# A change to a kernel

A Trainium2 kernel in raw Bass. Each change is traced through the code before it is run; then its result is given, and at the end why.

## The inputs

From the reference program:

~~~python
D_MODEL = 1024
BATCH = 1
SEQ = 512
DEPTH = 2
N_MIXERS = 3
HEAD_DIM = 64
DIFF_HEADS = D_MODEL // (2 * HEAD_DIM)
ATTN_QBLOCK = 128
DIL_HEADS = D_MODEL // HEAD_DIM
DIL_PATTERNS = ((128, 1), (512, 4), (2048, 16))
DIL_QBLOCK = 64
RWKV_HEADS = D_MODEL // HEAD_DIM
DECAY_LORA = 64
AAA_LORA = 64
GATE_LORA = 128
MEM_LEN = 256
XATT_HEADS = 4
D_FF = 2816
CONV_WIDTH = 3
ALPHA = (2 * DEPTH) ** 0.25
BETA = (8 * DEPTH) ** -0.25
LN_EPS = 1e-5
GN_EPS = 64e-5
NEG_INF = -1e30
N_A = len(range(0, DEPTH, N_MIXERS))
N_B = len(range(1, DEPTH, N_MIXERS))
N_C = len(range(2, DEPTH, N_MIXERS))
DEPTH_2 = 1
CHUNK = 64
GLA_HEADS = 4
GLA_DK = 64
GLA_DV = 128
GLA_GATE_RANK = 16
GLA_TAU = 16.0
ATT_HEADS = 8
ATT_DH = 64
IDX_HEADS = 8
IDX_DH = 32
TOPK_MAX = 256
Q_BLOCK = CHUNK
REL_BUCKETS = 32
REL_MAX_DIST = 128
N_GROUPS = 4
EXPERTS_PER_GROUP = 8
N_EXPERTS = N_GROUPS * EXPERTS_PER_GROUP
EXPERT_TOPK = 2
D_EXPERT = 128
EPS = 1e-6
GLA_QK_W = GLA_HEADS * GLA_DK
def setup_inputs(seed=0):
    out = dict(first_inputs(seed))
    for name, value in second_inputs(seed + 1).items():
        if name != "x":
            out[name + "_2"] = value
    return out
def setup_inputs(seed=0):
    import zlib
    import numpy as np
    out = dict(_drawn_inputs(seed))
    spreads = {}
    factors = {'diff_lambda': 5.7,
     'diff_subln': 3.174,
     'ffn_conv_b': 3.189,
     'g_gla_2': 10.674,
     'g_q_2': 8.0,
     'g_k_2': 8.0,
     'b_rg_2': 26.809,
     'b_re_2': 17.576,
     'rel_bias_2': 4.168,
     'g_ffn_2': 2.86}
    for name, (base, spread) in spreads.items():
        noise = np.random.default_rng([zlib.crc32(name.encode()), seed]).standard_normal(out[name].shape)
        drawn = base * np.exp(spread * noise) if base else spread * noise
        out[name] = jnp.asarray(drawn.astype(out[name].dtype))
    for name, factor in factors.items():
        out[name] = (out[name] * factor).astype(out[name].dtype)
    return out
~~~

## The kernel

This version passes the check below. Parts that the changes do not touch are left out, as marked.

~~~python
import math
from contextlib import ExitStack
import numpy as np
import concourse.bass as bass
from concourse import mybir
F32 = mybir.dt.float32
F32R = mybir.dt.float32r
ALU = mybir.AluOpType
ACT = mybir.ActivationFunctionType
AX_X = mybir.AxisListType.X
P = 128
T = 512
TT = T // P
D = 1024
KC = D // P
M = 256
LAYERS = 2
ALPHA = (2 * LAYERS) ** 0.25
UC = 256
HIDDEN_PARTS = (8, 8, 6)
FF = 2816
# ... lines 22 to 27 left out
EXPERTS, PART_EXPERTS, GROUPS, PER_GROUP = 32, 8, 4, 8
# ... lines 29 to 37 left out
R_LNG, R_LNB, R_GMIX, R_GFFN, R_SUBLN, R_GGLA, R_GQ, R_GK = 0, 48, 96, 104, 112, 113, 114, 115
R_CONVB = 66
class Lin:
    def __init__(self, base, step=0, reg=None):
        self.base, self.step, self.reg = base, step, reg
    def __add__(self, k):
        return Lin(self.base + k, self.step, self.reg)
    def __mul__(self, k):
        return Lin(self.base * k, self.step * k, self.reg)
    def half(self):
        assert self.step % 2 == 0
        return Lin(self.base // 2, self.step // 2, self.reg)
    @property
    def v(self):
        return self.base if self.reg is None or self.step == 0 else self.reg * self.step + self.base
    def at(self):
        return slice(self.base, self.base + 1) if self.reg is None or self.step == 0 else bass.ds(self.v, 1)
def tables():
# ... lines 56 to 63 left out
    const = np.concatenate([eye, half, np.full((P, P), 1 / D, f), np.full((P, P), 1 / P, f), later, rep,
# ... lines 65 to 82 left out
def program(nc, a, out):
    with ExitStack() as ctx:
        base = (nc.sbuf_base + 31) // 32 * 32
        def at(name, kb, shape, dt=F32):
            return nc.alloc_sbuf_tensor_at(name, shape, dt, offset=base + int(kb * 1024))
        def sem(name):
            return ctx.enter_context(nc.semaphore(name))
        LAG = 3
        X = at("X", 0, [P, KC, T])
        xh = at("xh", 16, [P, KC, T], F32R)
        xl = at("xl", 32, [P, KC, T], F32R)
# ... lines 94 to 96 left out
        const = at("const", 96, [P, 7, P])
        ident, half_mean, mean_d, mean_p, later, rep32, idx8 = (const[:, n, :] for n in range(7))
        par = at("par", 99.5, [P, 3, P])
# ... lines 100 to 105 left out
        acc_s = at("acc_s", 203.75, [P, 1, T])
        acc_q = at("acc_q", 205.75, [P, T])
# ... lines 108 to 118 stand in the diff
        d_v = at("d_v", A0 + 16, [P, 2, TT, UC])
        d_bias = at("d_bias", A0 + 24, [P, ZW])
# ... lines 121 to 128 left out
        l_v = at("l_v", A0 + 24, [P, 2, 3, TT, UC])
        l_bias = at("l_bias", A0 + 48, [P, DILW])
# ... lines 131 to 137 stand in the diff
        x_v = at("x_v", A0 + 32, [P, 2, D])
        x_q = at("x_q", A0, [P, KC, T])
        x_pt = at("x_pt", A0 + 40, [P, 8, T])
        x_e = at("x_e", A0 + 16, [P, 2, 4 * M])
# ... lines 142 to 165 left out
        m_tmp = at("m_tmp", A0 + 18, [P, 2, TT, GROUPS, PER_GROUP])
        m_e = at("m_e", A0 + 19, [P, 5, TT, PER_GROUP])
# ... lines 168 to 174 stand in the diff
        s_e = at("s_e", A0 + 53, [P, LAG + 1, T])
        s_pt = at("s_pt", A0, [P, 2, T])
# ... lines 177 to 184 left out
        ps = ctx.enter_context(nc.psum_tensor("ps", [P, 8, T], F32))
        flat = ps[:, :, :].rearrange("p b n -> p (b n)")
        scratch = nc.dram_tensor("cw_scratch", [EXPERTS, T], F32).ap()
        zscratch = nc.dram_tensor("z_scratch", [8, 1024], F32).ap()
# ... lines 189 to 210 left out
        UNITS = 239
        raw_in = [sem("raw_in0"), sem("raw_in1")]
# ... lines 213 to 221 stand in the diff
        xh_ready, xl_ready = sem("xh_ready"), sem("xl_ready")
        scaled, sq_done, acc_s_done, acc_q_done = sem("scaled"), sem("sq_done"), sem("acc_s_done"), sem("acc_q_done")
        stat_mm, ln_act, ln_dve = sem("stat_mm"), sem("ln_act"), sem("ln_dve")
        cent, nrm, z_ready = sem("cent"), sem("nrm"), sem("z_ready")
        dbias_in = sem("dbias_in")
        d_qk, d_scored, d_negm, d_exp, d_rec, d_mix = (sem("d_" + n) for n in ("qk", "scored", "negm", "exp", "rec", "mix"))
        d_half, d_tr, d_ptr, d_pv, d_osb, d_st, d_ln, d_on, d_z = (
            sem("d_" + n) for n in ("half", "tr", "ptr", "pv", "osb", "st", "ln", "on", "z"))
        ah_ready, al_ready = sem("ah_ready"), sem("al_ready")
# ... lines 231 to 237 stand in the diff
            sem(n) for n in ("sm_done", "wi_tr", "wi_s", "i_qk", "i_relu", "i_acc", "i_max", "i_cut",
                             "i_mask", "i_edge"))
        wa_in, g_z, g_abs, g_la, g_lat, g_tot, g_ex, g_kd, g_u, g_state, g_o, g_sq, g_st_mm, g_ln, g_n, g_y, \
            g_hh, g_ll = (sem(n) for n in ("wa_in", "g_z", "g_abs", "g_la", "g_lat", "g_tot", "g_ex", "g_kd", "g_u",
                                           "g_state", "g_o", "g_sq", "g_st_mm", "g_ln", "g_n", "g_y", "g_hh",
                                           "g_ll"))
        q_sq, q_mm, q_ln, q_n = (sem("q_" + n) for n in ("sq", "mm", "ln", "n"))
        sz_in = [sem("sz_in0"), sem("sz_in1")]
        s_bm, s_qk, s_scored, s_negm, s_exp, s_rec, s_mix, s_tr, s_ptr, s_pv, s_hh, s_ll = (
            sem("s_" + n) for n in ("bm", "qk", "scored", "negm", "exp", "rec", "mix", "tr", "ptr", "pv", "hh", "ll"))
        b_sum = sem("b_sum")
        rt_cp = sem("rt_cp")
        rb_in, r_step, r_act, cw_tr, cw_cp, cw_out = (sem(n) for n in ("rb_in", "r_step", "r_act", "cw_tr", "cw_cp",
# ... lines 251 to 257 stand in the diff
        MIXED = 7
        def dil_units(pg, j):
# ... lines 260 to 283 left out
        def emptied(eng, u):
            eng.wait_ge(drained[slot_of(u)], (u.half() * 2 + 2).v)
# ... lines 286 to 301 left out
        def _(sp):
# ... lines 303 to 308 left out
            def square(u, w, col, k0=0, kcs=KC):
                w3 = w.rearrange("(k p) n -> p k n", p=P)
                h = kcs // 2
                cols = bass.ds(col, UC)
                load(u, (lambda s: raw[:, s, 0:h, :], w3[:, k0:k0 + h, cols]),
                     (lambda s: raw[:, s, h:kcs, :], w3[:, k0 + h:k0 + kcs, cols]))
            def pair(u, w, c0, c1):
# ... lines 316 to 343 stand in the diff
                square(Lin(u), qkv, u // 3 * UC + u % 3 * D)
            sp.dma_start(d_bias[:], a["diff_bias"]).then_inc(dbias_in, 16)
            for u in range(2, 12):
                diff_unit(u)
            def after_attention(layer, w_o):
# ... lines 349 to 355 stand in the diff
                over(sp, U_MEM[layer], 8, lambda u, k: square(u, kv, (k * UC).v))
                over(sp, U_MQ[layer], 4, lambda u, k: square(u, a["xatt_w_q"][layer], (k * UC).v))
                over(sp, U_MO[layer], 4, lambda u, k: square(u, a["xatt_w_o"][layer], (k * UC).v))
                u0, f0 = U_FF[layer], 0
                for n in HIDDEN_PARTS:
                    win = a["ffn_w_in"][layer]
                    over(sp, u0, n, lambda u, k: pair(u, win, ((k + f0) * P).v, ((k + f0) * P + FF).v))
                    wout = a["ffn_w_out"][layer]
                    over(sp, u0 + n, 4, lambda u, k: square(u, wout, (k * UC).v, k0=f0, kcs=n))
                    u0, f0 = u0 + n + 4, f0 + n
            after_attention(0, a["diff_w_o"][0])
            sp.wait_ge(zs_out, 16)
            for h in range(8):
                sp.dma_start(zcopies[h:h + 1, :, :], zscratch[h:h + 1, :].unsqueeze(1).to_broadcast([1, P, 1024])
# ... lines 370 to 391 left out
            sp.wait_ge(xh_ready, KC * 6 + 1)
# ... lines 393 to 440 left out
            for part in range(EXPERTS // PART_EXPERTS):
# ... lines 442 to 445 left out
                if part == 0:
                    expert_weights(Lin(u0), Lin(0))
                    expert_weights(Lin(u0 + 1), Lin(1))
                    sp.wait_ge(xh_ready, KC * 8 + 1)
# ... lines 450 to 458 left out
                    over(sp, u0, PART_EXPERTS, expert)
                h = PART_EXPERTS // 2
# ... lines 461 to 470 stand in the diff
            def low(u, n=UC):
                s = slot_of(u)
                pool.wait_ge(hi_done, (u + 1).v)
                pool.tensor_tensor(wl[:, s, :, 0:n], raw[:, s, :, 0:n], wh[:, s, :, 0:n].bitcast(F32), ALU.subtract
# ... lines 475 to 498 left out
        def _(act):
            def high(u, n=UC):
                s = slot_of(u)
                if u.step == 0 and u.base >= UNITS:
                    return
                act.wait_ge(raw_in[s], (u.half() * 32 + 32).v)
                if u.base >= 2:
                    act.wait_ge(chunk_done, (u * 2 + -2).v)
                act.activation(wh[:, s, :, 0:n], raw[:, s, :, 0:n], ACT.Copy).then_inc(hi_done, 1)
# ... lines 508 to 511 left out
            def copy_half(u, j, dst, func=ACT.Copy, scale=1.0):
                done(u, j)
                act.activation(dst(j), bank(j), func, scale=scale).then_inc(drained[slot_of(u)], 1)
            def copy_out(u, dst, func=ACT.Copy, scale=1.0):
# ... lines 516 to 539 stand in the diff
                          scale=1.0 if role else 1 / DIFF_SLOPES[2 * g + j])
            def diff_exp(n):
# ... lines 542 to 548 left out
            def diff_copy(n):
# ... lines 550 to 553 left out
                act.activation(d_pt[:, h % 2, :, i * P:(i + 1) * P],
                               ps[:, 6 + n % 2].rearrange("p (k q) -> p k q", k=TT), ACT.Copy).then_inc(d_ptr, 1)
            def diff_head(h, stage):
                if stage == 0:
# ... lines 558 to 560 left out
                    act.activation(d_o[:], ps[:, 2], ACT.Copy).then_inc(d_osb, 1)
# ... lines 562 to 569 left out
                else:
                    act.wait_ge(d_on, h + 1)
                    act.activation(ps[:, 3], t2[:, 0], ACT.Copy, scale=subln8).then_inc(d_z, 1)
                    act.wait_ge(d_z, h + 1)
                    act.activation(ah[:, h], ps[:, 3], ACT.Copy).then_inc(ah_ready, 1)
            def diff_step(n):
                if n < DIFF_ITEMS:
                    diff_exp(n)
                    for u, role, q in diff_units(n):
                        if q == 1 and role < 2:
                            diff_store(u, role, 0)
                        if q == 3:
                            done(u, 1)
                            high(u + 2)
                            if role < 2:
                                diff_store(u, role, 1)
# ... lines 586 to 590 left out
            act.wait_ge(xl_ready, KC)
            for u in range(3):
                if u < 2:
                    diff_store(Lin(u), u, 0)
                done(Lin(u), 1)
# ... lines 596 to 602 stand in the diff
                    copy_half(u, 0, lambda j: l_q[:, pg % 2, p], scale=inv_slope[:, pg:pg + 1])
                    done(u, 1)
                    high(u + 2)
                    copy_half(u, 1, lambda j: l_k[:, pg % 2, p])
                else:
                    done(u, 1)
                    high(u + 2)
# ... lines 610 to 615 left out
            def dil_copy(n, turn):
# ... lines 617 to 619 left out
                act.activation(l_pt[:, n % 2, turn], ps[:, 3], ACT.Copy).then_inc(l_ptr, 1)
            def dil_high(pg):
                act.wait_ge(l_pv, TT * pg + TT)
                act.activation(ah[:, pg], ps[:, 2], ACT.Copy).then_inc(l_ah, 1)
# ... lines 624 to 643 left out
            def norm(n, g_row, b_row=None, keep=False, memory=None):
# ... lines 645 to 660 left out
                for c in range(KC):
# ... lines 662 to 665 left out
                    if not keep and c >= 2:
                        act.wait_ge(xl_ready, KC * event + c - 1)
# ... lines 668 to 670 left out
                    else:
                        act.activation(by_class, as_u_j(t2[:, c % 2]), ACT.Identity,
                                       scale=par[:, 0, g_row + c:g_row + c + 1],
                                       bias=par[:, 0, b_row + c:b_row + c + 1]).then_inc(z_ready, 1)
# ... lines 675 to 679 left out
                    else:
                        act.activation(xh[:, c], z, ACT.Copy).then_inc(xh_ready, 1)
# ... lines 682 to 686 left out
            def square_one(u, k, n, j):
                c = k * 2 + j
                act.wait_ge(drained[slot_of(u)], (u.half() * 2 + (j + 1)).v)
                act.wait_ge(acc_q_done, (c + KC * min(n, 6)).v)
                act.activation(t2[:, j:j + 1], X[:, c.at(), :], ACT.Square).then_inc(sq_done, 1)
            def residual(u0, n):
                def body(u, k):
                    square_one(u, k, n, 0)
                    done(u, 1)
                    high(u + 2)
# ... lines 697 to 701 left out
                high(Lin(u0 + 5))
            def skip(u, k):
                done(u, 1)
# ... lines 705 to 712 stand in the diff
                u0 = U_WO[layer]
                for k in range(2):
                    square_one(Lin(u0 + k), Lin(k), n, 0)
                    done(Lin(u0 + k), 1)
                    high(Lin(u0 + k + 2))
# ... lines 718 to 721 left out
                high(Lin(u0 + 4))
# ... lines 723 to 725 left out
                high(Lin(u0 + 5))
                u0 = U_MEM[layer]
                def memory_unit(k):
                    u = Lin(u0 + k)
                    if k < 4:
                        done(u, 0)
                        act.activation(x_k[:, 2 * k], bank(0)[:, 0:M], ACT.Copy).then_inc(drained[slot_of(u)], 1)
                    done(u, 1)
                    high(u + 2)
                    if k < 4:
                        act.activation(x_k[:, 2 * k + 1], bank(1)[:, 0:M], ACT.Copy).then_inc(drained[slot_of(u)], 1)
# ... lines 737 to 739 left out
                def queries(u, k):
                    for j in range(2):
# ... lines 742 to 744 left out
                        act.activation(x_q[:, (k * 2 + j).at(), :], ps[:, j:j + 1],
                                       ACT.Copy).then_inc(drained[slot_of(u)], 1)
# ... lines 747 to 765 left out
                for c in range(KC):
                    act.wait_ge(x_pv, KC * layer + c + 1)
                    act.activation(ah[:, c], ps[:, 4 + c % 4], ACT.Copy).then_inc(x_ah, 1)
# ... lines 769 to 771 left out
                for part, width in enumerate(HIDDEN_PARTS):
                    def hidden(u, k):
# ... lines 774 to 778 left out
                        act.wait_ge(drained[s], (u.half() * 2 + 1).v)
                        act.activation(f_g[:, b], f_c[:, b], ACT.Gelu).then_inc(f_gd, 1)
                        done(u, 1)
                        high(u + 2)
                        act.wait_ge(drained[s], (u.half() * 2 + 2).v)
                        act.activation(ah[:, k.at(), :], f_y[:, b:b + 1], ACT.Copy).then_inc(f_hh, 1)
# ... lines 785 to 789 left out
                    u0, f0 = u0 + width + 4, f0 + width
                norm(n0 + 2, R_LNG + 8 * (n0 + 2), R_LNB + 8 * (n0 + 2), keep=layer == 1)
            after_attention(0)
            act.wait_ge(xl_ready, 4 * KC)
            act.wait_ge(lbias_in, 32)
            for unit in dil_first():
                dil_project(*unit)
            for n, (pg, j) in enumerate(DIL_STEPS):
                dil_step(n, dil_units(pg, j))
            for n in range(len(DIL_STEPS) - 2, len(DIL_STEPS)):
# ... lines 800 to 803 left out
            norm(6, R_GMIX)
            def unit(u, dst, func=ACT.Copy, scale=1.0):
# ... lines 806 to 811 left out
            act.activation(sm_t[0:80, :], ps[0:80, 0, :], ACT.Copy).then_inc(sm_done, 1)
            done(Lin(U_SM), 1)
            high(Lin(U_SM + 2))
            act.activation(i_k[:], ps[:, 1], ACT.Copy).then_inc(drained[s], 1)
            act.sem_inc(drained[s], 1)
# ... lines 817 to 828 left out
            for k in range(2):
                u = Lin(U_VA + k)
                for j in range(2):
# ... lines 832 to 834 left out
                    act.activation(g_v[:, 2 * j:2 * j + 2, k * UC:(k + 1) * UC],
                                   bank(j).rearrange("p (t n) -> p t n", t=2), ACT.Copy
                                   ).then_inc(drained[slot_of(u)], 1)
# ... lines 838 to 934 left out
            def gate(u, k, dst):
                half = u.step == 0 and u.base + 2 >= U_BR
                for j in range(2):
# ... lines 938 to 940 left out
                    act.activation(dst[:, (k * 2 + j).at(), :], ps[:, j:j + 1],
                                   ACT.Sigmoid).then_inc(drained[slot_of(u)], 1)
            over(act, U_GA, 4, lambda u, k: gate(u, k, gate_a))
            over(act, U_GB, 4, lambda u, k: gate(u, k, gate_b))
            def branch(u, k, n=P):
# ... lines 946 to 948 left out
                act.activation(xh[:, k.at(), :], zz[:, k.base % 2:k.base % 2 + 1, :], ACT.Copy).then_inc(xh_ready, 1)
# ... lines 950 to 956 left out
            act.activation(rt_t[:], ps[0:36, 0, :], ACT.Copy).then_inc(rt_cp, 1)
# ... lines 958 to 963 left out
            def expert(u, e):
                s, b = slot_of(u), e.base % 2
                done(u, 0)
                act.activation(f_g[:, b], bank(0), ACT.Silu).then_inc(drained[s], 1)
# ... lines 968 to 970 left out
                act.activation(ah[:, Lin(e.base % 8, e.step, e.reg).at(), :], f_y[:, b:b + 1], ACT.Copy).then_inc(m_hh, 1)
            for part in range(EXPERTS // PART_EXPERTS):
                u0, e0 = U_EX + part * (PART_EXPERTS + 4), part * PART_EXPERTS
                if part == 0:
                    for k in range(2):
                        s = (u0 + k) % 2
                        done(Lin(u0 + k), 0)
                        act.activation(f_g[:, k], ps[:, 0], ACT.Silu).then_inc(drained[s], 1)
                        done(Lin(u0 + k), 1)
                        high(Lin(u0 + k + 2))
                    act.wait_ge(cw_tr, 1)
                    act.activation(m_cwt[:], ps[0:EXPERTS, 4, :], ACT.Copy).then_inc(cw_cp, 1)
                    act.wait_ge(cw_cp, 1)
                    act.dma_start(scratch, m_cwt[:]).then_inc(cw_out, 16)
                    for k in range(2):
                        act.wait_ge(m_y, k + 1)
                        act.activation(ah[:, k], f_y[:, k], ACT.Copy).then_inc(m_hh, 1)
                    over(act, u0 + 2, PART_EXPERTS - 2, lambda u, k: expert(u, k + 2), peel=0)
# ... lines 989 to 998 stand in the diff
                return ps[:, j]
            def done(u, j):
                dve.wait_ge(chunk_done, (u * 2 + (j + 1)).v)
            def own(sem_, value):
                dve.wait_ge(sem_, value.v if isinstance(value, Lin) else value)
# ... lines 1004 to 1009 stand in the diff
            own(lam_d, 2)
            for n in range(2):
                dve.reduce_sum(lam_s[:, n:n + 1], lamb[:, 2 * n, :], axis=AX_X).then_inc(lam_d, 1)
            dve.wait_ge(lam_x, 1)
# ... lines 1014 to 1022 stand in the diff
                dve.tensor_copy(d_v[:, u.base // 3 % 2, 2 * j:2 * j + 2, :], bank(j).rearrange("p (t n) -> p t n", t=2)
                                ).then_inc(drained[slot_of(u)], 1)
# ... lines 1025 to 1050 left out
            def diff_step(n):
                if n >= 9 and (n - 9) % TT == 0:
                    h = (n - 9) // TT
                    dve.wait_ge(ah_ready, h + 1)
                    dve.tensor_tensor(al[:, h], ps[:, 3], ah[:, h].bitcast(F32), ALU.subtract).then_inc(al_ready, 1)
# ... lines 1056 to 1123 left out
            def update(u, k, r=None, n=None):
# ... lines 1125 to 1128 left out
                for j in range(2):
# ... lines 1130 to 1134 left out
                    if r == 3:
                        dve.tensor_tensor(by_class(xc), by_class(xc), classes(psum), ALU.add).then_inc(drained[s], 1)
                    else:
                        dve.tensor_tensor(xc, xc, psum, ALU.add).then_inc(drained[s], 1)
                    if n is not None and c.base < KC - 1:
                        if n < 6:
                            own(drained[s], u.half() * 2 + (j + 1))
# ... lines 1142 to 1149 left out
            def norm(n, rms=False, keep=False):
                event, on_act = NORM_AT[n]
                def centre(c):
                    dve.tensor_tensor(X[:, c], X[:, c], ps[:, MEAN], ALU.subtract).then_inc(cent, 1)
# ... lines 1154 to 1163 left out
                for c in range(KC + 1):
                    if c < KC:
# ... lines 1166 to 1171 left out
                        dve.tensor_tensor(t2[:, c % 2], X[:, c], ps[:, RSTD], ALU.mult).then_inc(nrm, 1)
                    e = c - 1
                    if e >= 0 and not keep:
                        dve.wait_ge(xh_ready, KC * event + e + 1)
                        dve.tensor_tensor(xl[:, e], ps[:, 2 + e % 2], xh[:, e].bitcast(F32), ALU.subtract
                                          ).then_inc(xl_ready, 1)
            def after_attention(layer):
                n0 = 3 * layer
                u0 = U_WO[layer]
                clear_sums()
                for k in range(2):
# ... lines 1183 to 1189 stand in the diff
                norm(n0)
                for k in range(4):
                    u = Lin(U_MEM[layer] + 4 + k)
                    for j in range(2):
                        done(u, j)
                        dve.tensor_copy(x_v[:, j, k * UC:(k + 1) * UC], bank(j)[:, 0:UC]
                                        ).then_inc(drained[slot_of(u)], 1)
# ... lines 1197 to 1217 left out
                for c in range(KC):
                    dve.wait_ge(x_ah, KC * layer + c + 1)
                    dve.tensor_tensor(al[:, c], ps[:, 4 + c % 4], ah[:, c].bitcast(F32), ALU.subtract).then_inc(x_al, 1)
# ... lines 1221 to 1224 left out
                for part, width in enumerate(HIDDEN_PARTS):
                    def hidden(u, k):
# ... lines 1227 to 1234 left out
                        dve.scalar_tensor_tensor(out=f_c[:, b, 0:T - 1], in0=bank(0)[:, 1:T], scalar=w2,
                                                 in1=f_c[:, b, 0:T - 1], op0=ALU.mult, op1=ALU.add
                                                 ).then_inc(drained[s], 1)
# ... lines 1238 to 1282 left out
            for i in range(1, TT):
                w = P * (i + 1)
                row = i_m[:, i, 0:w]
# ... lines 1286 to 1330 left out
            for n in range(8):
                if n % 4 == 0:
                    dve.wait_ge(q_ln, 3 + n // 4)
                x, row = ((s_q, R_GQ), (s_k, R_GK))[n // 4]
# ... lines 1335 to 1470 left out
        def _(pe):
# ... lines 1472 to 1478 left out
            def flip(dst, src):
                return pe.transpose(dst, src, ident)
# ... lines 1481 to 1503 left out
            def rows(u, hi, lo, tiles=TT, bank=0):
# ... lines 1505 to 1507 left out
            def rows_of(u, s, t, hi, lo, halves=1, bank=0):
                j, side = (t // 2, t % 2) if halves == 1 else (t, 0)
# ... lines 1510 to 1518 left out
            def quarter(u, group, q):
# ... lines 1520 to 1522 left out
                if group is not None:
                    rows_of(u, s, q, xh, xl)
# ... lines 1525 to 1529 left out
                for kc in range(4 * (q % 2), 4 * (q % 2) + 4):
                    mm = triple(ps[:, j], wh[:, s, kc, cols], wl[:, s, kc, cols], xh[:, kc], xl[:, kc],
# ... lines 1532 to 1554 stand in the diff
                h, i, par_ = n // TT, n % TT, n // 8 % 2
                if n % 8 == 0:
                    emptied(pe, Lin(3 * (n // 8)))
                    emptied(pe, Lin(3 * (n // 8) + 1))
# ... lines 1559 to 1564 left out
            def diff_flip(n):
# ... lines 1566 to 1568 left out
                for k in range(TT):
                    tr = flip(ps[:, 6 + n % 2, k * P:(k + 1) * P], d_e[:, n % 3, k * P:(k + 1) * P])
                tr.then_inc(d_tr, 1)
# ... lines 1572 to 1587 left out
            def diff_step(n):
                if n < DIFF_ITEMS:
                    diff_scores(n)
                    for u, role, q in diff_units(n):
                        quarter(u, 0 if role == 2 else None, q)
# ... lines 1593 to 1596 left out
                    diff_flip(n - 2)
            def differential(ready):
# ... lines 1599 to 1604 stand in the diff
                j, par_ = n % TT, n // TT % 2
                cols = slice(j * P, (j + 1) * P)
# ... lines 1607 to 1618 left out
            def dil_flip(n, turn):
# ... lines 1620 to 1623 left out
                for k in range(TT):
                    hd, k0 = (turn, k) if turn < 2 else (k // 2, TT + k % 2)
                    tr = flip(ps[:, 3, k * P:(k + 1) * P], l_e(n, hd)[:, k0 * P:(k0 + 1) * P])
                tr.then_inc(l_tr, 1)
# ... lines 1628 to 1669 left out
            def stats(n):
# ... lines 1671 to 1675 left out
                pe.wait_ge(drained[last % 2], last // 2 * 2 + 2)
                pe.matmul(ps[:, MEAN], mean_d, X[:, KC - 1], start=False, stop=True).then_inc(mean_mm, 1)
                pe.wait_ge(sq_done, KC * n + KC)
                pe.matmul(ps[:, SQUARE], mean_d, t2[:, 1], start=False, stop=True).then_inc(stat_mm, 1)
            def after_attention(layer):
                n0 = 3 * layer
                u0 = U_WO[layer]
# ... lines 1683 to 1695 stand in the diff
                stats(n0)
                for k in range(4):
                    columns(Lin(U_MEM[layer] + k), mh, ml, width=M)
                for k in range(4):
                    rows(Lin(U_MEM[layer] + 4 + k), mh, ml, tiles=2)
                first = split_ready(n0 + 1)
                over(pe, U_MQ[layer], 4, lambda u, k: columns(u, xh, xl, ready=first if k.base == 0 else None))
                emptied(pe, Lin(U_MQ[layer] + 2))
                emptied(pe, Lin(U_MQ[layer] + 3))
                for i in range(TT + 2):
# ... lines 1706 to 1715 left out
                    if i >= 2:
# ... lines 1717 to 1721 left out
                        for k in range(8):
                            tr = flip(ps[:, 2 * b + k // 4, (k % 4) * P:(k % 4 + 1) * P],
                                              x_e[:, b, k * P:(k + 1) * P])
                        tr.then_inc(x_tr, 1)
# ... lines 1726 to 1764 left out
            for t in range(TT):
                tr = pe.transpose(ps[:, 4, t * 8:(t + 1) * 8], sm_t[32:40, t * P:(t + 1) * P], ident[32:40, 32:40])
            tr.then_inc(wi_tr, 1)
            pe.wait_ge(wi_s, 1)
            for m in range(8 * (TT - 1)):
                i, h = m // 8 + 1, m % 8
                rows_ = slice(32 * (h % 4), 32 * (h % 4) + 32)
# ... lines 1772 to 1840 left out
            for l in range(ITEMS + LAG + 1):
# ... lines 1842 to 1850 left out
                if LAG <= l < ITEMS + LAG:
# ... lines 1852 to 1855 left out
                    for k in range(n % TT + 1):
                        tr = flip(ps[:, 6 + n % 2, k * P:(k + 1) * P], s_e[:, n % (LAG + 1), k * P:(k + 1) * P])
                    tr.then_inc(s_tr, 1)
# ... lines 1859 to 1888 left out
            for t in range(TT):
                if t == 0:
                    free(Lin(U_RT), 1)
                tr = pe.transpose(ps[:, 1, t * 36:(t + 1) * 36], rt_t[:, t * P:(t + 1) * P],
                                  ident[0:36, 0:36])
            tr.then_inc(chunk_done, 1)
            for part in range(EXPERTS // PART_EXPERTS):
                u0, e0 = U_EX + part * (PART_EXPERTS + 4), part * PART_EXPERTS
                if part == 0:
                    columns(Lin(u0), xh, xl)
                    columns(Lin(u0 + 1), xh, xl)
                    pe.wait_ge(r_step, 30)
                    for t in range(TT):
                        tr = pe.transpose(ps[0:EXPERTS, 4, t * P:(t + 1) * P],
                                          m_cw[:, t].rearrange("p g e -> p (g e)"), ident)
                    tr.then_inc(cw_tr, 1)
                    over(pe, u0 + 2, PART_EXPERTS - 2, lambda u, k: columns(u, xh, xl), peel=0)
                else:
# ... lines 1907 to 1935 stand in the diff
~~~

## The check

Each version is built for the chip and then run in the instruction-level simulator with its race detector on. The run must end, and the outputs must be finite and agree with the reference within bounds. A version can fail by a data race, a semaphore race, a deadlock, NaN or inf, wrong values, a read of memory that it has not written, or a refusal by the build. The simulator fills memory that was never written with NaN and refuses most reads of bytes that still belong to an earlier tile.

## Change 1, to the kernel above

~~~diff
--- before.py
+++ after.py
@@ -108,11 +108,9 @@
         ah = at("ah", 114, [P, KC, T], F32R)
         al = at("al", 130, [P, KC, T], F32R)
         A0 = 146
-        xrows = at("xrows", 0, [P, TT, D])
-        prow = at("prow", A0, [P, 3, P])
-        lamb = at("lamb", A0 + 2, [P, 4, 64])
-        hot = at("hot", A0 + 4, [32, 1024])
-        relb = at("relb", A0 + 8, [32, 8])
+        lamb = at("lamb", 106, [P, 4, 64])
+        relb = at("relb", 107, [32, 8])
+        hot = at("hot", 110, [32, 1024])
         zline = at("zline", 203.75, [8, 1024])
         d_q = at("d_q", A0, [P, 2, 2, T])
         d_k = at("d_k", A0 + 8, [P, 2, 2, T])
@@ -131,7 +129,7 @@
         l_e01 = at("l_e01", 102, [P, 4, 768])
         l_e2 = at("l_e2", A0 + 52.5, [P, 2, 768])
         l_pt = at("l_pt", 0, [P, 2, 3, T])
-        mrows = at("mrows", A0, [P, 2, D])
+        memory_in = at("memory_in", A0, [P, KC, M])
         mh = at("mh", A0 + 8, [P, KC, M], F32R)
         ml = at("ml", A0 + 16, [P, KC, M], F32R)
         x_k = at("x_k", A0 + 24, [P, KC, M])
@@ -168,7 +166,6 @@
         m_g = at("m_g", A0 + 20, [P, 16, TT])
         m_oh = at("m_oh", A0 + 20.5, [P, 3, TT, GROUPS])
         m_cwt = at("m_cwt", A0 + 22, [EXPERTS, T])
-        orow = at("orow", 16, [P, TT, D])
         s_z = at("s_z", A0 + 38, [P, 2, ZW])
         s_b = at("s_b", A0 + 45, [P, 2, T])
         s_t = at("s_t", A0 + 49, [P, 2, T])
@@ -213,9 +210,11 @@
         hi_done, lo_done = sem("hi_done"), sem("lo_done")
         chunk_done = sem("chunk_done")
         drained = [sem("drained0"), sem("drained1")]
-        x_in, p_in, m_in, lam_in, z_in, zs_out = (sem(n) for n in ("x_in", "p_in", "m_in", "lam_in", "z_in", "zs_out"))
+        x_in = [sem(f"x_in{n}") for n in range(4)]
+        const_in, p_in, m_in, lam_in, z_in, zs_out = (
+            sem(n) for n in ("const_in", "p_in", "m_in", "lam_in", "z_in", "zs_out"))
         zc_out, mean_mm, keep_mm = sem("zc_out"), sem("mean_mm"), sem("keep_mm")
-        xt_done, par_t, par_s = sem("xt_done"), sem("par_t"), sem("par_s")
+        par_s = sem("par_s")
         z_mm, z_cp = sem("z_mm"), sem("z_cp")
         lam_d, lam_x = sem("lam_d"), sem("lam_x")
         ones_set = sem("ones_set")
@@ -231,7 +230,7 @@
         lbias_in = sem("lbias_in")
         l_qk, l_scored, l_negm, l_exp, l_rec, l_mix, l_tr, l_ptr, l_pv, l_ah, l_al = (
             sem("l_" + n) for n in ("qk", "scored", "negm", "exp", "rec", "mix", "tr", "ptr", "pv", "ah", "al"))
-        mt_done, mh_done, ml_done = sem("mt_done"), sem("mh_done"), sem("ml_done")
+        mh_done, ml_done = sem("mh_done"), sem("ml_done")
         x_qk, x_max, x_negm, x_exp, x_rec, x_mix, x_tr, x_ptr, x_pv, x_ah, x_al = (
             sem("x_" + n) for n in ("qk", "max", "negm", "exp", "rec", "mix", "tr", "ptr", "pv", "ah", "al"))
         sm_done, wi_tr, wi_s, i_qk, i_relu, i_acc, i_max, i_cut, i_mask, i_edge = (
@@ -251,7 +250,7 @@
                                                                       "cw_out"))
         mw_in = [sem("mw_in0"), sem("mw_in1")]
         m_y, m_hh, m_hl = sem("m_y"), sem("m_hh"), sem("m_hl")
-        o_tr, o_cp, o_out = sem("o_tr"), sem("o_cp"), sem("o_out")
+        o_out = sem("o_out")
         f_cd, f_left, f_gd, f_hh, f_hl = (sem("f_" + n) for n in ("c", "left", "g", "hh", "hl"))
         NORM_AT = [(n + 1, 3 * n + 3) for n in range(6)] + [(6, 20), (8, 22)]
         MEAN, SQUARE, VAR, RSTD = 4, 5, 6, 7
@@ -316,28 +315,15 @@
                 w3 = w.rearrange("(k p) n -> p k n", p=P)
                 load(u, (lambda s: raw[:, s, :, 0:P], w3[:, :, bass.ds(c0, P)]),
                      (lambda s: raw[:, s, :, P:UC], w3[:, :, bass.ds(c1, P)]))
-            sp.dma_start(xrows[:], a["x"][0].rearrange("(t p) d -> p t d", p=P)).then_inc(x_in, 16)
-            sp.dma_start(const[:], a["const"].rearrange("p (n m) -> p n m", m=P)).then_inc(x_in, 16)
+            qkv = a["diff_w_qkv"][0]
+            square(Lin(0), qkv, 0)
+            for n in range(4):
+                sp.dma_start(X[:, 2 * n:2 * n + 2, :], a["x"][:, 2 * n:2 * n + 2, :]).then_inc(x_in[n], 16)
+            square(Lin(1), qkv, D)
             sp.dma_start(lamb[:, :, :].rearrange("p a b -> p (a b)"),
                          a["diff_lambda"].rearrange("o a b -> o (a b)").to_broadcast([P, 256])).then_inc(lam_in, 16)
-            qkv = a["diff_w_qkv"][0]
-            for role in range(2):
-                square(Lin(role), qkv, role * D)
-            def prows(row, block_, view):
-                n = view.shape[0]
-                sp.dma_start(prow[row:row + n, block_, 0:view.shape[1]], view).then_inc(p_in, 16)
-            prows(R_LNG, 0, a["ln_g"].rearrange("l s (c p) -> (l s c) p", p=P))
-            prows(R_LNB, 0, a["ln_b"].rearrange("l s (c p) -> (l s c) p", p=P))
-            prows(R_GMIX, 0, a["g_mix_2"][0].rearrange("(c p) -> c p", p=P))
-            prows(R_GFFN, 0, a["g_ffn_2"][0].rearrange("(c p) -> c p", p=P))
-            prows(R_SUBLN, 0, a["diff_subln"])
-            prows(R_GGLA, 0, a["g_gla_2"])
-            for side in range(2):
-                for row, name in ((R_GQ, "g_q_2"), (R_GK, "g_k_2")):
-                    sp.dma_start(prow[row:row + 1, 0, 64 * side:64 * side + 64], a[name]).then_inc(p_in, 16)
-            for layer in range(LAYERS):
-                prows(0, 1 + layer, a["ffn_conv_w"][layer].rearrange("w (c p) -> (w c) p", p=P))
-                prows(R_CONVB, 1 + layer, a["ffn_conv_b"][layer].rearrange("(c p) -> c p", p=P))
+            sp.dma_start(par[:], a["params"]).then_inc(p_in, 16)
+            sp.dma_start(const[:], a["const"].rearrange("p (n m) -> p n m", m=P)).then_inc(const_in, 16)
             sp.dma_start(hot[:], a["onehot"]).then_inc(z_in, 16)
             sp.dma_start(relb[:], a["rel_bias_2"]).then_inc(z_in, 16)
             def diff_unit(u):
@@ -349,7 +335,7 @@
                 for k in range(2):
                     square(Lin(U_WO[layer] + k), w_o, k * UC)
                 sp.wait_ge((al_ready, l_al)[layer], 8)
-                sp.dma_start(mrows[:], a["mem"][0].rearrange("(t p) d -> p t d", p=P)).then_inc(m_in, 16)
+                sp.dma_start(memory_in[:], a["mem"]).then_inc(m_in, 16)
                 for k in range(2, 4):
                     square(Lin(U_WO[layer] + k), w_o, k * UC)
                 kv = a["xatt_w_kv"][layer]
@@ -461,10 +447,10 @@
                 over(sp, u0 + PART_EXPERTS, 4, lambda u, k: load(
                     u, (lambda s: raw[:, s, 0:h, :], w_down[:, e0:e0 + h, bass.ds((k * UC).v, UC)]),
                     (lambda s: raw[:, s, h:KC, :], w_down[:, e0 + h:e0 + 2 * h, bass.ds((k * UC).v, UC)])))
-            orows = out[0].rearrange("(t p) d -> p t d", p=P)
-            for q in range(4):
-                sp.wait_ge(o_cp, 2 * q + 2)
-                sp.dma_start(orows[:, :, q * UC:(q + 1) * UC], orow[:, :, q * UC:(q + 1) * UC]).then_inc(o_out, 16)
+            for k in range(4):
+                u = UNITS - 4 + k
+                sp.wait_ge(drained[u % 2], u // 2 * 2 + 2)
+                sp.dma_start(out[:, 2 * k:2 * k + 2, :], X[:, 2 * k:2 * k + 2, :]).then_inc(o_out, 16)
             sp.wait_ge(o_out, 64)
         @block.gpsimd
         def _(pool):
@@ -516,24 +502,22 @@
                 copy_half(u, 0, dst, func, scale)
                 high(u + 2)
                 copy_half(u, 1, dst, func, scale)
+            for c in range(KC):
+                act.wait_ge(x_in[c // 2], 16)
+                act.activation(xh[:, c], X[:, c], ACT.Copy).then_inc(xh_ready, 1)
+                if c == 1:
+                    high(Lin(0))
+            high(Lin(1))
             act.wait_ge(lam_d, 4)
             act.activation(lam_e, lam_s, ACT.Exp).then_inc(lam_x, 1)
-            for c in range(KC):
-                act.wait_ge(xt_done, c + 1)
-                act.activation(xh[:, c], ps[:, c % 4], ACT.Copy).then_inc(xh_ready, 1)
-            high(Lin(0))
-            high(Lin(1))
-            act.wait_ge(par_t, 1)
-            for n, rows_ in enumerate((R_GK + 1, 88, 88)):
-                act.activation(par[:, n, 0:rows_], ps[:, 4, n * P:n * P + rows_], ACT.Copy).then_inc(par_s, 1)
-            act.wait_ge(par_s, 3)
+            act.wait_ge(p_in, 16)
             act.activation(subln8, par[:, 0, R_SUBLN:R_SUBLN + 1], ACT.Copy, scale=1 - LAMBDA_INIT).then_inc(par_s, 1)
-            act.wait_ge(z_mm, 2)
-            for j in range(2):
-                act.activation(zline[:, j * T:(j + 1) * T], ps[0:8, 5 + j], ACT.Copy).then_inc(z_cp, 1)
-            act.wait_ge(z_cp, 2)
-            act.dma_start(zscratch, zline[:]).then_inc(zs_out, 16)
-            act.wait_ge(zs_out, 16)
+            def bias_line():
+                act.wait_ge(z_mm, 2)
+                for j in range(2):
+                    act.activation(zline[:, j * T:(j + 1) * T], ps[0:8, 5 + j], ACT.Copy).then_inc(z_cp, 1)
+                act.wait_ge(z_cp, 2)
+                act.dma_start(zscratch, zline[:]).then_inc(zs_out, 16)
             def diff_store(u, role, j):
                 g = u.base // 3
                 copy_half(u, j, lambda j: (d_q, d_k)[role][:, g % 2, j],
@@ -596,7 +580,10 @@
                 high(Lin(u + 2))
                 if u < 2:
                     diff_store(Lin(u), u, 1)
+            bias_line()
             for n in range(DIFF_ITEMS + 5):
+                if n == TT:
+                    act.wait_ge(zs_out, 16)
                 diff_step(n)
             def dil_project(u, pg, p, group):
                 if group is None:
@@ -705,8 +692,8 @@
                 high(u + 2)
             def memory(layer):
                 for b in range(4):
-                    act.wait_ge(mt_done, 4 * layer + b + 1)
-                    act.activation(mh[:, 2 * b:2 * b + 2, :], ps[:, 4 + b].rearrange("p (k t) -> p k t", k=2), ACT.Copy
+                    act.wait_ge(m_in, 16 * layer + 16)
+                    act.activation(mh[:, 2 * b:2 * b + 2, :], memory_in[:, 2 * b:2 * b + 2, :], ACT.Copy
                                    ).then_inc(mh_done, 1)
             def after_attention(layer):
                 n0 = n = 3 * layer
@@ -989,10 +976,6 @@
                 else:
                     over(act, u0, PART_EXPERTS, lambda u, k: expert(u, k + e0))
                 over(act, u0 + PART_EXPERTS, 4, skip)
-            for c in range(KC):
-                act.wait_ge(o_tr, c + 1)
-                act.activation(orow[:, :, c * P:(c + 1) * P], ps[:, 4 + c % 4].rearrange("p (t n) -> p t n", t=TT),
-                               ACT.Copy).then_inc(o_cp, 1)
         @block.vector
         def _(dve):
             def bank(j):
@@ -1004,6 +987,9 @@
             dve.memset(ones[:], 1.0).then_inc(ones_set, 1)
             dve.memset(eps_ln, LN_EPS).then_inc(ones_set, 1)
             dve.memset(eps_rms, RMS_EPS).then_inc(ones_set, 1)
+            for c in range(KC):
+                dve.wait_ge(xh_ready, c + 1)
+                dve.tensor_tensor(xl[:, c], X[:, c], xh[:, c].bitcast(F32), ALU.subtract).then_inc(xl_ready, 1)
             dve.wait_ge(lam_in, 16)
             for n in range(2):
                 dve.tensor_tensor(lamb[:, 2 * n, :], lamb[:, 2 * n, :], lamb[:, 2 * n + 1, :], ALU.mult).then_inc(lam_d, 1)
@@ -1014,9 +1000,6 @@
             dve.tensor_tensor(neglam, lam_e[:, 1:2], lam_e[:, 0:1], ALU.subtract).then_inc(lam_d, 1)
             own(lam_d, 5)
             dve.tensor_scalar(neglam, neglam, LAMBDA_INIT, None, ALU.subtract).then_inc(lam_d, 1)
-            for c in range(KC):
-                dve.wait_ge(xh_ready, c + 1)
-                dve.tensor_tensor(xl[:, c], ps[:, c % 4], xh[:, c].bitcast(F32), ALU.subtract).then_inc(xl_ready, 1)
             own(lam_d, 6)
             def diff_values(u, j):
                 done(u, j)
@@ -1183,7 +1166,7 @@
                     update(Lin(u0 + k), Lin(k), n0, n0)
                 for b in range(4):
                     dve.wait_ge(mh_done, 4 * layer + b + 1)
-                    dve.tensor_tensor(ml[:, 2 * b:2 * b + 2, :], ps[:, 4 + b].rearrange("p (k t) -> p k t", k=2),
+                    dve.tensor_tensor(ml[:, 2 * b:2 * b + 2, :], memory_in[:, 2 * b:2 * b + 2, :],
                                       mh[:, 2 * b:2 * b + 2, :].bitcast(F32), ALU.subtract).then_inc(ml_done, 1)
                 for k in range(2, 4):
                     update(Lin(u0 + k), Lin(k), n0, n0)
@@ -1532,23 +1515,6 @@
                                 kc == 0, kc == KC - 1)
                 if q % 2:
                     mm.then_inc(chunk_done, 1)
-            pe.wait_ge(x_in, 32)
-            for c in range(KC):
-                if c >= 4:
-                    pe.wait_ge(xl_ready, c - 3)
-                for t in range(TT):
-                    tr = flip(ps[:, c % 4, t * P:(t + 1) * P], xrows[:, t, c * P:(c + 1) * P])
-                tr.then_inc(xt_done, 1)
-            pe.wait_ge(p_in, 16 * 14)
-            pe.transpose(ps[:, 4, 0:R_GK + 1], prow[0:R_GK + 1, 0, :], ident[0:R_GK + 1, 0:R_GK + 1])
-            pe.transpose(ps[:, 4, P:P + 88], prow[0:88, 1, :], ident[0:88, 0:88])
-            pe.transpose(ps[:, 4, 2 * P:2 * P + 88], prow[0:88, 2, :], ident[0:88, 0:88]).then_inc(par_t, 1)
-            pe.wait_ge(z_in, 32)
-            for j in range(2):
-                pe.matmul(ps[0:8, 5 + j, :], relb[:], hot[:, j * T:(j + 1) * T], start=True, stop=True).then_inc(z_mm, 1)
-            pe.wait_ge(par_s, 3)
-            pe.wait_ge(z_cp, 2)
-            pe.wait_ge(xl_ready, KC)
             def split_ready(event):
                 return lambda kc: pe.wait_ge(xl_ready, KC * event + kc + 1)
             def diff_scores(n):
@@ -1599,6 +1565,12 @@
                 columns(Lin(0), xh, xl, ready=ready)
                 columns(Lin(1), xh, xl)
                 rows(Lin(2), xh, xl)
+                pe.wait_ge(z_in, 32)
+                for j in range(2):
+                    pe.matmul(ps[0:8, 5 + j, :], relb[:], hot[:, j * T:(j + 1) * T], start=True, stop=True
+                              ).then_inc(z_mm, 1)
+                pe.wait_ge(z_cp, 2)
+                pe.wait_ge(const_in, 16)
                 for n in range(DIFF_ITEMS + 4):
                     diff_step(n)
             def dil_scores(n):
@@ -1683,13 +1655,6 @@
                 got = (al_ready, l_al)[layer]
                 columns(Lin(u0), ah, al, ready=lambda kc: pe.wait_ge(got, kc + 1))
                 columns(Lin(u0 + 1), ah, al)
-                pe.wait_ge(m_in, 16 * (layer + 1))
-                for b in range(4):
-                    for k in range(2):
-                        for t in range(2):
-                            tr = flip(ps[:, 4 + b, k * M + t * P:k * M + (t + 1) * P],
-                                              mrows[:, t, (2 * b + k) * P:(2 * b + k + 1) * P])
-                    tr.then_inc(mt_done, 1)
                 columns(Lin(u0 + 2), ah, al)
                 columns(Lin(u0 + 3), ah, al)
                 pe.wait_ge(ml_done, 4 * (layer + 1))
@@ -1907,29 +1872,38 @@
                     over(pe, u0, PART_EXPERTS, lambda u, k: columns(u, xh, xl))
                 over(pe, u0 + PART_EXPERTS, 4, lambda u, k: columns(
                     u, ah, al, ready=(lambda kc: pe.wait_ge(m_hl, e0 + kc + 1)) if k.base == 0 else None))
-            emptied(pe, Lin(UNITS - 2))
-            emptied(pe, Lin(UNITS - 1))
-            for c in range(KC):
-                if c >= 4:
-                    pe.wait_ge(o_cp, c - 3)
-                for t in range(TT):
-                    tr = flip(ps[:, 4 + c % 4, t * P:(t + 1) * P], X[:, c, t * P:(t + 1) * P])
-                tr.then_inc(o_tr, 1)
 _INS = ["x", "mem", "diff_w_qkv", "diff_lambda", "diff_subln", "diff_w_o", "dil_w_qkv", "dil_w_o", "xatt_w_q",
         "xatt_w_kv", "xatt_w_o", "ffn_w_in", "ffn_conv_w", "ffn_conv_b", "ffn_w_out", "ln_g", "ln_b", "g_mix_2",
         "w_in_2", "w_alpha2_2", "b_alpha_2", "g_gla_2", "w_br_gla_2", "g_q_2", "g_k_2", "rel_bias_2", "w_br_att_2",
         "w_out_2", "g_ffn_2", "w_rg_2", "b_rg_2", "w_re_2", "b_re_2", "w_gate_2", "w_up_2", "w_down_2"]
+def by_chunk(rows):
+    return np.ascontiguousarray(rows.reshape(rows.shape[0], KC, P).transpose(2, 1, 0))
+def parameters(inputs):
+    par = np.zeros((P, 3, P), np.float32)
+    for row, name in ((R_LNG, "ln_g"), (R_LNB, "ln_b"), (R_GMIX, "g_mix_2"), (R_GFFN, "g_ffn_2"),
+                      (R_SUBLN, "diff_subln"), (R_GGLA, "g_gla_2")):
+        rows = inputs[name].reshape(-1, P)
+        par[:, 0, row:row + rows.shape[0]] = rows.T
+    for row, name in ((R_GQ, "g_q_2"), (R_GK, "g_k_2")):
+        par[:, 0, row] = np.tile(inputs[name].reshape(-1), 2)
+    for layer in range(LAYERS):
+        par[:, 1 + layer, 0:R_CONVB] = inputs["ffn_conv_w"][layer].reshape(-1, P).T
+        par[:, 1 + layer, R_CONVB:R_CONVB + FF // P] = inputs["ffn_conv_b"][layer].reshape(-1, P).T
+    return par
 def kernel(**inputs):
     import concourse.bacc as bacc
     from concourse.bass_utils import run_bass_kernel_spmd
     nc = bacc.Bacc("TRN2", target_bir_lowering=False, num_devices=1)
     host = {name: np.ascontiguousarray(inputs[name]) for name in _INS}
     host.update(tables())
+    host["x"] = by_chunk(inputs["x"][0])
+    host["mem"] = by_chunk(inputs["mem"][0])
+    host["params"] = parameters(inputs)
     arrays, aps = {}, {}
     for name, value in host.items():
         arrays[f"in_{name}"] = value
         aps[name] = nc.dram_tensor(f"in_{name}", value.shape, mybir.dt.from_np(value.dtype), kind="ExternalInput").ap()
-    out = nc.dram_tensor("out", (1, T, D), F32, kind="ExternalOutput").ap()
+    out = nc.dram_tensor("out", (P, KC, T), F32, kind="ExternalOutput").ap()
     program(nc, aps, out)
     result = run_bass_kernel_spmd(nc, [arrays], core_ids=[0])
-    return result.results[0]["out"]
+    return np.ascontiguousarray(result.results[0]["out"].transpose(2, 1, 0).reshape(1, T, D))
~~~

### Trace

1. Inventory, in diff order.
   - Buffers: `xrows`, `prow`, `orow` go. `lamb` moves to 106 KB, `relb` to 107, `hot` to 110. `mrows` becomes `memory_in`, [P, KC, M], at A0.
   - Semaphores: `x_in` becomes a list of four and `const_in` is new. `xt_done`, `par_t`, `mt_done`, `o_tr`, `o_cp` go.
   - SP: X, params and const load directly; memory loads into `memory_in`; the output is sent straight from `X`.
   - ACT: `xh` comes from `X`, `par` is no longer copied, `bias_line()` is moved, `memory` reads SBUF.
   - DVE: `xl` and `ml` read SBUF, with `xl` ahead of the lambda work.
   - PE: input, parameter, memory and output transposes go; the z matmuls move behind `rows(Lin(2), ...)`, writing banks 5 and 6.
   - Host: `by_chunk`, `parameters`, and `out` of shape (P, KC, T).

2. Layout of x. `rows.reshape(512, 8, 128).transpose(2, 1, 0)` gives (128, 8, 512), so element [p, c, t] is token t, feature 128c+p. The old flip put `xrows[:, t, c*P:(c+1)*P]` transposed into columns t*P of chunk c, the same layout. Memory gives (128, 8, 256); the old bank 4+b held chunks 2b and 2b+1 with M columns each, matching `memory_in[:, 2*b:2*b+2, :]`.

3. Layout of parameters. `ln_g` gives 48 rows at 0, `ln_b` 48 at 48, two sets of 8 rows at 96 and 104, then rows 112 and 113. `g_q_2` and `g_k_2` are tiled twice, matching the two `side` DMAs. Conv weights give 3*2816/128 = 66 rows, bias 22, ending at 88, matching the old 88-row transposes. The array is [P, 3, P], as `par` is.

4. X to xh and xl. SP sends X chunks 0-1 on `x_in[0]`, up to 6-7 on `x_in[3]`, 16 each. ACT at c=0 and 1 waits on `x_in[0]`, at c=7 on `x_in[3]`, each for 16. One DMA per semaphore means 16 denotes a full landing, which the Trainium skill's DMA page requires. DVE at c waits `xh_ready >= c+1`, then subtracts; both SBUF inputs start at partition 0, so the quadrants agree. After c=7 both counts stand at 8, as before, so later `KC * event` waits keep their values.

5. Could the early `high(Lin(0))` block? It waits for `raw_in[0] >= 32`; unit 0's two loads are issued first on SP and `u.base >= 2` is false, so there is no PE wait. Unit 1's load comes after X without needing anything from ACT. DVE waits only on `xh_ready`, then does lambda: two products (2), two sums (4), ACT's Exp after `lam_d >= 4`, then 5 and 6. ACT reaches that Exp after unit conversions that do not need DVE. No cycle.

6. Who may overwrite X? `l_pt` sits at 0 and DVE's scaling lines are left out. ACT passes `act.wait_ge(xl_ready, KC)` before its attention writes. The old kernel put untransposed rows at that address, so the first residual cannot have depended on X loaded there; xh and xl are the printed sources. The concealed DVE waits cannot be judged.

7. New addresses: `lamb` is 106-107 KB, `relb` 32 bytes from 107, `hot` 110-114, ending exactly at `ah`. Lines 100-105 are left out. `l_e01` spans 102-114, so persistent state cannot sit there. DVE reads lamb before its attention work; PE reads hot before `diff_step(0)`, and ACT's exponentials follow `z_mm >= 2`. The printed order protects all three buffers.

8. Removed PE waits. `x_in >= 32` covered const; projections need no identity, and `pe.wait_ge(const_in, 16)` precedes the first diff step, hence the first flip. `xl_ready >= KC` is replaced by `ready=ready` in `columns(Lin(0), ...)`; the caller is left out, while `split_ready` supplies kc+1. `par_s >= 3` guarded bank 4, which is no longer used for that. No printed line waits for more than one `par_s`.

9. Is `subln8` visible before ACT reads it? ACT writes it after `p_in >= 16`, then `bias_line` waits on its own later `z_cp` increments. ACT is strict FIFO, and the first use additionally lies beyond `d_on`; the later completion covers the earlier write.

10. Moved bias line. ACT handles units 0, 1 and 2: stores for 0 and 1, interleaved with `high(2)`, `high(3)`, and then `high(4)`. PE does columns 0 and 1 and rows 2 without z results; DVE drains unit 2. `high(4)` wants raw_in[0] at 96 and chunk_done at 6, both reachable. PE then waits `z_in >= 32`, raises `z_mm` to 2, ACT copies banks 5 and 6, and PE waits `z_cp >= 2` before diff work. That closes both the deadlock and the PSUM collision.

11. `zline` covers 203.75-207.75, over `acc_s` and `acc_q`. ACT waits `zs_out >= 16` at n=4; `clear_sums()` is reached by DVE only after attention, whose later heads need ACT steps beyond n=4. SP's zcopies retain their own `zs_out` wait.

12. Memory. SP waits for `al_ready` or `l_al` at 8 before writing A0..A0+8, the old 8 KiB span. ACT waits `m_in` 16, then 32 for layer 1. DVE reads after `mh_done`; PE waits `ml_done` 4 or 8 before kv, so `x_q` at A0 cannot precede DVE's reads. The memory DMA is issued ahead of unit U_WO+2's load, and memory itself needs nothing from columns for U_WO+3. The removed `m_in` wait also led PE past attention; `ml_done` before `stats` retains that chain.

13. Output. u is 235, 236, 237, 238, with thresholds `drained[1] >= 236`, `drained[0] >= 238`, `drained[1] >= 238`, `drained[0] >= 240`. Slot 0 has 120 units and slot 1 has 119, so totals are 240 and 238. The increment is on DVE's `xc` add itself, and unit 235+k covers chunks 2k and 2k+1. DVE is in order, so unit 237 cannot stand in for 235. Four DMAs give `o_out` 64. The host's (2, 1, 0) transpose restores token-major rows.

14. Legality: the new ACT and DVE operands are fp32 SBUF inputs with F32R outputs. Six semaphores disappear and five appear, so that count falls. Some `_INS` tensors are now unread; no printed line makes that an error.

15. No fault follows from the printed lines. The riskiest new accesses are hot and lamb in shared space, closed by `z_mm`/`z_cp` and DVE order, and the direct X output, closed by `drained`. The forecast is a pass; the residual risk lies in left-out users of 106-114 KB or renamed semaphores.

Verdict before the run: it passes the check (chance of passing: 86 in 100).

### Result

The version passed the check. It also gave the right result on a Trainium2 chip.

## Why change 1 passed

A near version failed with a data race:

~~~text
RaceCondition: Single-core race (core 0)
WRITE(acc_s_63) without proper synchronization with prior op READ(zline_70) that updates zs_out to 16, but this WRITE only waited on zs_out >= 0. The prior op is SDMA packets on HWDGE queue of Activation (qActDynamicHW) engines 0,1,2,3,4,5,6,7 (#0 on engine 0).
Prior Instruction I-1441 : ACT DMACopy wait:S[z_cp]>=2 out=[dt.float32@z_scratch_set:[[1024, 8], [1, 1024]]] in=[dt.float32@zline_70_set:[[1024, 8], [1, 1024]]] queue=qActDynamicHW mode=Copy oob_is_err=True cce_op=AluOpType.bypass single_packet=False ant_dge_precooked=True  update:S[zs_out]+=16
[cut]
~~~

From that version to this one:

~~~diff
--- before.py
+++ after.py
@@ -583,4 +583,6 @@
             bias_line()
             for n in range(DIFF_ITEMS + 5):
+                if n == TT:
+                    act.wait_ge(zs_out, 16)
                 diff_step(n)
             def dil_project(u, pg, p, group):
@@ -778,5 +780,4 @@
             act.wait_ge(xl_ready, 4 * KC)
             act.wait_ge(lbias_in, 32)
-            act.wait_ge(zs_out, 16)
             for unit in dil_first():
                 dil_project(*unit)
~~~

The easiest place to break is `zline`. It starts at 203.75 KB and spans 4 KB, the same bytes as `acc_s` (from 203.75) and `acc_q` (from 205.75). `bias_line()` starts `act.dma_start(zscratch, zline[:])`, which goes on reading those bytes after it has been issued. Before the change, `act.wait_ge(zs_out, 16)` followed that DMA at once.

After it, the wait stands at `if n == TT`, before ACT's fifth attention step. ACT raises the later `ah_ready` counts only past that wait. DVE's `diff_step` waits on `ah_ready`, and layer 0's `clear_sums()` belongs to `after_attention`, so the full DMA completion precedes the sums.

The near version lacked this line. ACT's only wait on `zs_out` stood after `after_attention(0)`, ahead of `dil_first()`. The message names exactly this pair: the DMA's READ of `zline`, raising `zs_out` to 16, and a WRITE of `acc_s` that had only `zs_out >= 0` behind it. The writer is likely `clear_sums()`; the message does not name it, and its body is left out.

The deciding rule comes from the message: here the write of `acc_s` needs a wait chain covering the DMA's semaphore, `zs_out`. The Trainium skill's DMA page agrees that only the full 16 shows that the transfer is complete.

The trace in hindsight. The forecast was right. Step 11 decided it: it gives the overlap 203.75-207.75, the wait at n=4, and the attention chain before `clear_sums()`. Step 15 instead ranked `hot`, `lamb` and the output as riskiest, though the near version failed at step 11's place. The recounts hold: `drained` thresholds 236, 238, 238, 240; slot totals 240 and 238; `high(4)` at 96 and 6.

Steps 6, 7, 8 and 10 rested partly on left-out lines: DVE's scaling, the allocations between `par` and `acc_s`, the caller's `ready`, and unit 2's draining. The pass settles those doubts for the simulator, and the correct chip result supports the values computed there. The near version on a chip: not run.

To carry over. When a wait on a DMA that reads a shared buffer is moved later, check that it still precedes a signal which the next writer of those bytes waits for, not merely some later use of the DMA's destination.
